# A change to a kernel

A Trainium2 kernel in raw Bass. Each change is traced through the code before it is run; then its result is given, and at the end why.

## The inputs

From the reference program:

~~~python
D_MODEL = 2048
BATCH = 1
SEQ = 256
DEPTH = 1
CHUNK = 64
HEAD_DIM = 64
N_Q_HEADS = 16
N_KV_HEADS = 4
Q_PER_KV = N_Q_HEADS // N_KV_HEADS
ATTN_WINDOW = 128
WIN_CHUNKS = ATTN_WINDOW // CHUNK
ATTN_WIDTH = N_Q_HEADS * HEAD_DIM
KV_WIDTH = N_KV_HEADS * HEAD_DIM
SGU_BLOCK = 128
SGU_GROUPS = 8
SGU_GROUP_DIM = 128
SGU_WIDTH = SGU_GROUPS * SGU_GROUP_DIM
SGU_OFFSET = ATTN_WIDTH + 2 * KV_WIDTH
IN_WIDTH = SGU_OFFSET + 2 * SGU_WIDTH
N_BRANCHES = 2
N_GROUPS = 4
EXPERTS_PER_GROUP = 8
N_EXPERTS = N_GROUPS * EXPERTS_PER_GROUP
TOP_K_IN_GROUP = 2
EXPERT_FF = 256
NORM_EPS = 1e-6
NEG_INF = -1e30
kernel_name = "hybrid_swa_sink_sgu_hmoe_block"
_drawn_inputs = setup_inputs
def setup_inputs(seed: int = 0) -> dict:
    key = jax.random.key(seed)
    ks = jax.random.split(key, 24)
    f32 = jnp.float32
    L, D = DEPTH, D_MODEL
    def nrm(k, shape, scale):
        return jax.random.normal(k, shape, f32) * scale
    return {
        "x": nrm(ks[0], (BATCH, SEQ, D), 1.0),
        "norm_mix_g": 1.0 + nrm(ks[1], (L, D), 0.02),
        "w_in": nrm(ks[2], (L, D, IN_WIDTH), D ** -0.5),
        "b_in": nrm(ks[3], (L, IN_WIDTH), 0.01),
        "attn_sinks": nrm(ks[4], (L, N_Q_HEADS), 0.5),
        "norm_v_g": 1.0 + nrm(ks[5], (L, SGU_WIDTH), 0.02),
        "w_spatial": nrm(ks[6], (L, SGU_GROUPS, SGU_BLOCK, SGU_BLOCK), SGU_BLOCK ** -0.5),
        "b_spatial": 1.0 + nrm(ks[7], (L, SGU_GROUPS, SGU_BLOCK), 0.1),
        "w_gate": nrm(ks[8], (L, D, N_BRANCHES * D), D ** -0.5),
        "b_gate": nrm(ks[9], (L, N_BRANCHES * D), 0.01),
        "w_branch_a": nrm(ks[10], (L, ATTN_WIDTH, D), ATTN_WIDTH ** -0.5),
        "w_branch_b": nrm(ks[11], (L, SGU_WIDTH, D), SGU_WIDTH ** -0.5),
        "w_out": nrm(ks[12], (L, D, D), D ** -0.5),
        "norm_ffn_g": 1.0 + nrm(ks[13], (L, D), 0.02),
        "w_router_group": nrm(ks[14], (L, D, N_GROUPS), D ** -0.5),
        "b_router_group": nrm(ks[15], (L, N_GROUPS), 0.01),
        "w_router_expert": nrm(ks[16], (L, D, N_EXPERTS), D ** -0.5),
        "b_router_expert": nrm(ks[17], (L, N_EXPERTS), 0.01),
        "w_e_gate": nrm(ks[18], (L, N_EXPERTS, D, EXPERT_FF), D ** -0.5),
        "w_e_up": nrm(ks[19], (L, N_EXPERTS, D, EXPERT_FF), D ** -0.5),
        "w_e_down": nrm(ks[20], (L, N_EXPERTS, EXPERT_FF, D), EXPERT_FF ** -0.5),
        "norm_final_g": 1.0 + nrm(ks[21], (D,), 0.02),
    }
def setup_inputs(seed=0):
    import zlib
    import numpy as np
    out = dict(_drawn_inputs(seed))
    spreads = {}
    factors = {'attn_sinks': 8.0,
     'b_gate': 7.261,
     'b_router_group': 43.125,
     'norm_final_g': 7.633,
     'b_in': 3.54,
     'norm_v_g': 3.661,
     'b_router_expert': 3.764}
    for name, (base, spread) in spreads.items():
        noise = np.random.default_rng([zlib.crc32(name.encode()), seed]).standard_normal(out[name].shape)
        drawn = base * np.exp(spread * noise) if base else spread * noise
        out[name] = __import__('jax').numpy.asarray(drawn.astype(out[name].dtype))
    for name, factor in factors.items():
        out[name] = (out[name] * factor).astype(out[name].dtype)
    return out
~~~

## The kernel

This version passes the check below. Parts that the changes do not touch are left out, as marked.

~~~python
from contextlib import ExitStack
import concourse.bass as bass
from concourse import mybir
F32 = mybir.dt.float32
F32R = mybir.dt.float32r
I32 = mybir.dt.int32
U32 = mybir.dt.uint32
ALU = mybir.AluOpType
ACT = mybir.ActivationFunctionType
AX_X = mybir.AxisListType.X
P = 128
KB = 1024
CHUNK, HEAD, Q_PER_KV = 64, 64, 4
COLS = 512
PIECE = 2048
# ... lines 16 to 22 stand in the diff
    def __init__(self, eng, sem, base=0):
        self.eng, self.sem, self.base, self.n = eng, sem, base, 0
# ... lines 25 to 32 left out
def build_trunk(nc, a, out):
    T, D = a["x"].shape[1], a["x"].shape[2]
    TT, KT = T // P, D // P
# ... lines 36 to 38 left out
    NKV = NH // Q_PER_KV
# ... lines 40 to 46 left out
    EPG = NE // NG
    FF = a["w_e_gate"].shape[3]
    NR = NG + NE
    A1, A2 = 3, IN_W // COLS - 3
    NC = D // COLS
    C_ROUND0 = A1 + A2
    D_ROUND0 = C_ROUND0 + 3 * NC
    DENSE = ROUND * (D_ROUND0 + NC)
    NP = EPG // 2
# ... lines 56 to 58 left out
    with ExitStack() as ctx:
# ... lines 60 to 62 left out
        def at(name, kb, shape, dt=F32):
            nbytes = 4
            for n in shape[1:]:
                nbytes *= n
            assert kb * KB + nbytes <= room, name
            return nc.alloc_sbuf_tensor_at(name, shape, dt, offset=base + int(kb * KB))
        def sem(name):
            return ctx.enter_context(nc.semaphore(name))
        bank = [ctx.enter_context(nc.psum_tensor(f"bank{i}", [P, COLS], F32)) for i in range(8)]
# ... lines 72 to 77 left out
        whi = [at(f"whi{s}", kb, [P, PIECE], F32R) for s, kb in enumerate((16, 24))]
        wlo = [at(f"wlo{s}", kb, [P, PIECE], F32R) for s, kb in enumerate((32, 40))]
# ... lines 80 to 90 stand in the diff
        sq0 = at("sq0", 168, [P, D])
        proj = at("proj", 128, [P, TT, IN_W])
        merged = at("merged", 128, [P, TT, D])
        sga = at("sga", 144, [P, TT, COLS])
# ... lines 95 to 101 left out
        selp = at("selp", 176, [P, TT, NP + 1, CAP], F32R)
        sel = at("sel", 178.5, [P, TT, P])
        selT = at("selT", 179.5, [P, T], F32R)
        p2 = at("p2", 180.5, [P, NP, P])
        hid = at("hid", 182.5, [P, FF])
# ... lines 107 to 114 stand in the diff
        hg_lo = [at(f"hg_lo{t}", 128 + 8 * t, [P, D], F32R) for t in range(TT)]
        hgt = at("hgt", 180, [P, COLS])
        xT_f = at("xT_f", 64, [P, KT, P])
        f_gu = at("f_gu", 144, [P, 2, KT, FF])
# ... lines 119 to 128 left out
        before = at("before", 193, [P, P])
# ... lines 130 to 197 left out
        over = rsmall("over", [P, TT, NM])
# ... lines 199 to 205 left out
        cw = at("cw", 197, [P, NP, 16])
        w_left = at("w_left", 198, [P, TT, NG, EPG])
# ... lines 208 to 215 stand in the diff
        hi_made, lo_made, piece_used = sem("hi_made"), sem("lo_made"), sem("piece_used")
# ... lines 217 to 239 left out
        left_made, left_full, ctl_made = sem("left_made"), sem("left_full"), sem("ctl_made")
# ... lines 241 to 249 stand in the diff
        f_hT_made, f_dn_full, f_added, w_left_made = sem("f_hT_made"), sem("f_dn_full"), sem("f_added"), sem("w_left_made")
        scat_full, added = sem("scat_full"), sem("added")
# ... lines 252 to 255 left out
        def await_used(eng, n):
            eng.wait_ge(piece_used, n + (DENSE_PARTS + 1))
        def await_chunk(eng, t, full, n, last_piece):
            if t == 0:
                eng.wait_ge(full, n + 1)
            else:
                await_used(eng, last_piece)
        OUT_BANKS = (2, 3, 4, 5)
# ... lines 264 to 289 stand in the diff
            return w[0].rearrange("(k p) (c n) -> p k c n", p=P, n=COLS)
        w_in_v, w_gate_v, w_out_v = chunked(a["w_in"]), chunked(a["w_gate"]), chunked(a["w_out"])
        w_a_v, w_b_v = chunked(a["w_branch_a"]), chunked(a["w_branch_b"])
        b_in_v = a["b_in"].rearrange("a (c n) -> a c n", n=COLS)
        b_gate_v = a["b_gate"].rearrange("a (c n) -> a c n", n=COLS)
        wg_v = a["w_e_gate"][0].rearrange("e (p k) f -> e p k f", p=P)
        wu_v = a["w_e_up"][0].rearrange("e (p k) f -> e p k f", p=P)
        wd_v = a["w_e_down"][0].rearrange("e (k p) d -> e p k d", p=P)
# ... lines 298 to 300 left out
        def _(sp):
# ... lines 302 to 346 left out
            sp.dma_start(wr[:, :, 0:NG], a["w_router_group"][0].rearrange("(k p) n -> p k n", p=P)).then_inc(wr_in, 16)
# ... lines 348 to 361 stand in the diff
                if n == 1:
                    sp.wait_ge(mT_lo_made, 2 * NC)
                    sp.wait_ge(acc_free, 2 * (A1 + A2 + NC) + 2)
                    sp.wait_ge(gb_free, 2 * NC + 2)
# ... lines 366 to 437 stand in the diff
            more = sp.value_load(ctl[0:1, 0:1], min_val=0, max_val=1)
            with sp.If(more == 1):
                sp.wait_ge(added, 8 * NG)
                for t in range(TT):
                    with sp.Fori(0, NE) as e:
                        sp.wait_ge(f_added, 4 * e + (4 * NE * t + 4))
                        sp.dma_start(f_gu[:, 0, :, :], wg_v[e, :, :, :]).then_inc(f_in, 16)
                        sp.dma_start(f_gu[:, 1, :, :], wu_v[e, :, :, :]).then_inc(f_in, 16)
                        sp.dma_start(f_dn[:], wd_v[e, :, :, :]).then_inc(f_in, 16)
            for u in range(2 * TT):
                t, h = divmod(u, 2)
                cols = slice(h * D // 2, (h + 1) * D // 2)
# ... lines 450 to 472 left out
        def _(act):
# ... lines 474 to 615 left out
            def residual_turned(n):
                for t in range(TT):
                    act.wait_ge(hT_h_full, 2 * n + t + 1)
                    act.activation(hT[:, :, t * P:(t + 1) * P], bank[2 + t][:].rearrange("p (k t) -> p k t", k=4),
                                   ACT.Copy).then_inc(hT_h_made, 1)
            with act.Fori(1, NC) as n:
                dense_hi(n + D_ROUND0, 0)
                dense_hi(n + D_ROUND0, 1)
                for t in range(TT):
                    act.wait_ge(acc_free, 2 * (A1 + A2 + NC) + 2 * n + t + 1)
                    act.wait_ge(hT_h_made, 2 * n)
                    act.activation(h_chunk[:, t, :], resid[:, t, bass.ds(n * COLS - COLS, COLS)],
                                   ACT.Copy).then_inc(h_chunk_made, 1)
                residual_squares(n - 1)
# ... lines 630 to 663 stand in the diff
                act.wait_ge(g_sum_made, EPG * i + j + 1)
                for h in range(2):
                    rows = slice(h * CAP, (h + 1) * CAP)
                    act.activation(s_act[rows, :], g_sum[:], ACT.Silu,
# ... lines 668 to 716 stand in the diff
# ... lines 717 to 745 left out
        def _(dve):
# ... lines 747 to 1014 left out
            with dve.Fori(2, NC) as n:
# ... lines 1016 to 1018 left out
                for k in range(1, ROUND):
# ... lines 1020 to 1031 stand in the diff
            dve.wait_ge(sq_h_made, TT * NC + 1)
            dve.tensor_reduce(ssq[:, 2 * TT:3 * TT], ssq_h[:], AX_X, ALU.add).then_inc(ssq_made, TT)
            inverse_mean(2, D)
# ... lines 1035 to 1097 left out
            def pick_pairs(i):
                for t in range(TT):
                    for r in range(NP + 1):
                        dve.tensor_scalar(selp[:, t, r, :], slot_one[:, 0:CAP],
                                          pos[:, t, bass.ds(NP * i + (NG + r % NP), 1)],
                                          None, ALU.is_equal).then_inc(selp_made, 1)
            def pick(i):
                for t in range(TT):
# ... lines 1106 to 1115 stand in the diff
            order.link(dve.reciprocal(gval[:], gsum[:]))
            dve.wait_ge(ee_made, 1)
            order.link(dve.tensor_scalar(es1[:], ee[:], 1.0, None, ALU.add))
# ... lines 1119 to 1129 left out
            gathered_v(0, 5)
            for t in range(TT):
                n = 2 * TT + t
# ... lines 1133 to 1141 stand in the diff
                dve.tensor_tensor(g_sum[:], bank[j % 2][0:CAP, 0:FF], g_low[:], ALU.add).then_inc(g_sum_made, 1)
            def hidden(i, j):
# ... lines 1144 to 1149 stand in the diff
                src = bank[7][:, 0:16 * NP].rearrange("p (r n) -> p r n", r=NP)
                dve.tensor_copy(cw[0:CAP, :, 0:n], src[0:CAP, :, 0:n]).then_inc(cw_made, 1)
                dve.tensor_copy(cw[CAP:P, 1:NP, 0:n], src[CAP:P, 0:NP - 1, 0:n]).then_inc(cw_made, 1)
                dve.tensor_copy(cw[CAP:P, 0:1, 0:n], src[CAP:P, NP - 1:NP, 0:n]).then_inc(cw_made, 1)
                dve.wait_ge(cw_made, 3 * i + 3)
                for r in range(NP):
                    dve.tensor_scalar(p2[:, r, :], slot_one[:], cw[:, r, bass.ds(i + (EPG + 1), 1)], None,
                                      ALU.is_equal).then_inc(p2_made, 1)
            def find_left():
                dve.wait_ge(left_full, 1)
                order.link(dve.tensor_scalar(ctlf[:], bank[7][:, 256:257], 0.5, None, ALU.is_gt))
                dve.tensor_copy(ctl[:], ctlf[:]).then_inc(ctl_made, 1)
            def output_lo(i):
                for b in range(NC):
                    dve.wait_ge(o_hi_made, 4 * i + b + 1)
                    cols = slice(b * COLS, (b + 1) * COLS)
                    dve.tensor_tensor(o_lo[:, cols], bank[2 + b][:], o_hi[:, cols], ALU.subtract).then_inc(o_lo_made, 1)
            def add(i, units, order):
                for u in units:
                    dst, b, t = order[u]
                    dve.wait_ge(scat_full, 8 * i + u + 1)
                    h = resid[:, t, b * COLS:(b + 1) * COLS]
                    dve.tensor_tensor(h, bank[dst][:], h, ALU.add).then_inc(added, 1)
# ... lines 1173 to 1209 stand in the diff
            def output_rows(t):
                n = 3 * TT + t
                dve.wait_ge(rstd_made, n + 1)
                for h in range(2):
                    cols = slice(h * D // 2, (h + 1) * D // 2)
                    dve.scalar_tensor_tensor(out=y_out[:, t, cols], in0=resid[:, t, cols], scalar=rstd[:, n:n + 1],
                                             in1=gfin[:, cols], op0=ALU.mult, op1=ALU.mult).then_inc(y_made, 1)
# ... lines 1217 to 1253 left out
        def _(pe):
            def three(o, x_hi, x_lo, w_hi, w_lo, start, stop):
                pe.matmul(o, x_hi, w_hi, start=start, stop=False)
                pe.matmul(o, x_lo, w_hi, start=False, stop=False)
                return pe.matmul(o, x_hi, w_lo, start=False, stop=stop)
# ... lines 1259 to 1452 left out
            for t in range(TT):
                pe.wait_ge(acc_free, 2 * (A1 + A2 + NC) + 2 + 2 * (NC - 1) + t + 1)
# ... lines 1455 to 1461 stand in the diff
            pe.matmul(bank[3][:, 0:NM], before[:], member[:, 1, :], start=True, stop=False)
# ... lines 1463 to 1481 stand in the diff
                pe.wait_ge(hid_made, EPG * i + j + 1)
                for f in range(2):
# ... lines 1484 to 1517 stand in the diff
                                       selp[:, t, r:r + 2, :].rearrange("p r s -> p (r s)").bitcast(F32), ca[:, t, :],
                                       start=(t == 0), stop=(t == TT - 1))
                mm.then_inc(cw_full, 1)
            def count_left():
                pe.wait_ge(left_made, 1)
                pe.wait_ge(cw_made, 3)
                pe.matmul(bank[7][:, 256:257], ones[:], left[:, 0:1], start=True, stop=False)
                pe.matmul(bank[7][:, 256:257], ones[:], left[:, 1:2], start=False, stop=True).then_inc(left_full, 1)
            def scatter(i, units, order):
                for u in units:
                    dst, b, t = order[u]
                    cols, tok = slice(b * COLS, (b + 1) * COLS), slice(t * P, (t + 1) * P)
                    pe.wait_ge(o_lo_made, 4 * i + max(b, dst - 2 if dst in OUT_BANKS else 0) + 1)
                    pe.matmul(bank[dst][:], selT[:, tok], o_hi[:, cols], start=True, stop=False)
                    pe.matmul(bank[dst][:], selT[:, tok], o_lo[:, cols], start=False, stop=True).then_inc(scat_full, 1)
            def group_t(i, after_another, another_follows):
# ... lines 1534 to 1558 stand in the diff
                        pe.wait_ge(sel_made, TT * i + TT)
                        if after_another:
                            pe.wait_ge(added, 8 * i)
                        else:
                            pe.wait_ge(ctl_made, 1)
# ... lines 1564 to 1599 stand in the diff
# ... lines 1600 to 1602 left out
            with pe.If(more == 1):
                pe.wait_ge(added, 8 * NG)
                for t in range(TT):
                    if t:
                        pe.wait_ge(f_added, 4 * NE * t + 4)
                    for k4 in range(4):
                        if k4 > 1:
                            pe.wait_ge(f_xT_made, 4 * t + k4 - 1)
                        for k in range(4):
                            cols = slice((4 * k4 + k) * P, (4 * k4 + k + 1) * P)
# ... lines 1613 to 1652 left out
~~~

## The check

Each version is built for the chip and then run in the instruction-level simulator with its race detector on. The run must end, and the outputs must be finite and agree with the reference within bounds. A version can fail by a data race, a semaphore race, a deadlock, NaN or inf, wrong values, a read of memory that it has not written, or a refusal by the build. The simulator fills memory that was never written with NaN and refuses most reads of bytes that still belong to an earlier tile.

## Change 1, to the kernel above

~~~diff
--- before.py
+++ after.py
@@ -16,7 +16,7 @@
 ROUND = 4
 EPS = 1e-6
 DENSE_RAW, DENSE_PARTS = 4, 2
-ROW = 6
+RING = 12
 CAP = 64
 LOWEST = -3.0e38
 class Chain:
@@ -80,11 +80,13 @@
         actT_hi = at("actT_hi", 64, [P, KT, T], F32R)
         actT_lo = at("actT_lo", 80, [P, KT, T], F32R)
         raw = at("raw", 96, [P, DENSE_RAW, PIECE])
-        o_hi = at("o_hi", 112, [P, D], F32R)
-        o_lo = at("o_lo", 120, [P, D], F32R)
-        xe = at("xe", 64, [P, KT, NP, 2, CAP], F32R)
-        slot = [at(f"slot{q}", kb, [P, PIECE]) for q, kb in enumerate((96, 104, 144, 152, 160, 168))]
-        extra = [at(f"extra{n}", kb, [P, PIECE]) for n, kb in enumerate((112, 120))]
+        xe = at("xe", 64, [P, KT, NP, CAP])
+        slot = [at(f"slot{q}", kb, [P, PIECE])
+                for q, kb in enumerate((144, 152, 160, 168, 96, 104, 112, 120, 32, 40, 80, 88))]
+        d_hi = at("d_hi", 16, [P, PIECE], F32R)
+        d_lo = at("d_lo", 24, [P, PIECE], F32R)
+        o_hi = at("o_hi", 16, [P, D], F32R)
+        o_lo = at("o_lo", 24, [P, D], F32R)
         x0 = at("x0", 128, [P, TT, D])
         xs0 = at("xs0", 144, [P, 4 * TT, KT // 4, P])
         g_rows = at("g_rows", 160, [2 * KT, P])
@@ -107,8 +109,10 @@
         s_act = at("s_act", 183.5, [P, FF])
         g_low = at("g_low", 184.5, [CAP, FF])
         g_sum = at("g_sum", 185.5, [CAP, FF])
-        hT_e = at("hT_e", 186.5, [P, 2, P])
-        gfin = at("gfin", 80, [P, D])
+        hT_0 = at("hT_0", 186.5, [P, P])
+        hT_hi = at("hT_hi", 187, [P, P], F32R)
+        hT_lo = at("hT_lo", 187.5, [P, P], F32R)
+        gfin = at("gfin", 72, [P, D])
         y_out = at("y_out", 48, [P, TT, D])
         sq2 = at("sq2", 128, [P, D])
         hg_hi = [at(f"hg_hi{t}", 48 + 8 * t, [P, D], F32R) for t in range(TT)]
@@ -208,8 +212,7 @@
         x_in = [sem(f"x_in{n}") for n in range(2 * TT)]
         g_in, gv_in, wsp_in, bs_in, sink_in = (sem(n) for n in ("g_in", "gv_in", "wsp_in", "bs_in", "sink_in"))
         raw_in = [sem(f"raw_in{s}") for s in range(DENSE_RAW)]
-        slot_in = [sem(f"slot_in{q}") for q in range(ROW)]
-        extra_in = [sem(f"extra_in{n}") for n in range(2)]
+        slot_in = [sem(f"slot_in{q}") for q in range(RING)]
         bias_a_in, bias_b_in = sem("bias_a_in"), sem("bias_b_in")
         resid_in, g2_in, wr_in, br_in, gf_in = (sem(n) for n in ("resid_in", "g2_in", "wr_in", "br_in", "gf_in"))
         out_done = sem("out_done")
@@ -241,9 +244,9 @@
         selp_made, sel_made, selT_full, selT_made = sem("selp_made"), sem("sel_made"), sem("selT_full"), sem("selT_made")
         xe_full, xe_by_act, xe_by_dve = sem("xe_full"), sem("xe_by_act"), sem("xe_by_dve")
         cw_full, cw_made, p2_made = sem("cw_full"), sem("cw_made"), sem("p2_made")
-        e_hi, e_lo, gu_used, d_used = sem("e_hi"), sem("e_lo"), sem("gu_used"), sem("d_used")
+        d_hi_made, d_lo_made, gu_used, d0_used, d1_used = (sem(n) for n in ("d_hi_made", "d_lo_made", "gu_used", "d0_used", "d1_used"))
         g_low_made, g_sum_made, silu_made, hid_made = sem("g_low_made"), sem("g_sum_made"), sem("silu_made"), sem("hid_made")
-        hT_full, hT_made = sem("hT_full"), sem("hT_made")
+        hT_full, hT_made, hT_lo_made = sem("hT_full"), sem("hT_made"), sem("hT_lo_made")
         o_full, o_hi_made, o_lo_made = sem("o_full"), sem("o_hi_made"), sem("o_lo_made")
         f_in, f_xT_full, f_xT_made, f_gu_full = sem("f_in"), sem("f_xT_full"), sem("f_xT_made"), sem("f_gu_full")
         f_silu_made, f_hid_made, f_hT_full = sem("f_silu_made"), sem("f_hid_made"), sem("f_hT_full")
@@ -264,26 +267,17 @@
         SCATTER = [(2, 0, 0), (3, 0, 1), (4, 1, 0), (5, 1, 1), (6, 2, 0), (7, 2, 1), (6, 3, 0), (7, 3, 1)]
         SCATTER_LAST = [(6, 0, 0), (7, 1, 0), (0, 2, 0), (1, 3, 0), (2, 0, 1), (3, 1, 1), (4, 2, 1), (5, 3, 1)]
         def gate_up_at(j, k4):
-            return 2 + k4 if j == 0 else (0, 1, 3, 4)[k4]
+            return k4 if j == 0 else 6 * j - 2 + (0, 1, 3, 4)[k4]
         def down_at(j, f):
-            return (j + 1, (2, 5)[f]) if j + 1 < EPG else (EPG, f)
-        def place(i, j, q):
-            first = isinstance(i, int) and i == 0
-            if first and j == 1 and q in (2, 3):
-                return extra[q - 2], extra_in[q - 2], 16 if q == 2 else 32
-            if q in (0, 1):
-                count = 240 * i + (32 * j if j < EPG else 240)
-            elif q in (2, 5):
-                count = 144 * i + 32 + 16 * j
-            else:
-                count = 256 * i + 32 * (j + 1)
-            if q in (2, 3) and not (first and j == 0):
-                count = count - (16 if q == 2 else 32)
-            return slot[q], slot_in[q], count
-        def hi_count(i, j, k4):
+            return 6 * EPG - 2 + f if j == EPG - 1 else 6 * j + 4 + (2, 5)[f]
+        PIECES = 6 * EPG
+        DOWNS = [down_at(j, f) for j in range(EPG) for f in range(2)]
+        assert PIECES % RING == 0
+        def arrived(i, n):
+            sizes = [16 if m in DOWNS else 32 for m in range(n % RING, PIECES, RING)]
+            return sum(sizes) * i + sum(sizes[:n // RING + 1])
+        def gu_count(i, j, k4):
             return 4 * EPG * i + 4 * j + k4
-        def down_count(i, j, f):
-            return 2 * EPG * i + 2 * j + f
         x_v = a["x"].rearrange("b (t p) d -> p (b t) d", p=P)
         out_v = out.rearrange("b (t p) d -> p (b t) d", p=P)
         def chunked(w):
@@ -348,14 +342,14 @@
             sp.dma_start(wr[:, :, NG:NR], a["w_router_expert"][0].rearrange("(k p) n -> p k n", p=P)).then_inc(wr_in, 16)
             with sp.Fori(1, NC) as n:
                 load_c(n)
-            def load_gate_up(i, j, k4, e):
-                dst, arrived, _ = place(i, j, gate_up_at(j, k4))
+            def load_gate_up(j, k4, e):
+                n = gate_up_at(j, k4) % RING
                 for h in range(2):
-                    sp.dma_start(dst[:, h * KB:(h + 1) * KB].rearrange("p (k f) -> p k f", f=FF),
-                                 (wg_v, wu_v)[h][e + j, :, 4 * k4:4 * k4 + 4, :]).then_inc(arrived, 16)
-            def load_down(i, j, f, e):
-                dst, arrived, _ = place(i, *down_at(j, f))
-                sp.dma_start(dst[:], wd_v[e + j, :, f, :]).then_inc(arrived, 16)
+                    sp.dma_start(slot[n][:, h * KB:(h + 1) * KB].rearrange("p (k f) -> p k f", f=FF),
+                                 (wg_v, wu_v)[h][e + j, :, 4 * k4:4 * k4 + 4, :]).then_inc(slot_in[n], 16)
+            def load_down(j, f, e):
+                n = down_at(j, f) % RING
+                sp.dma_start(slot[n][:], wd_v[e + j, :, f, :]).then_inc(slot_in[n], 16)
             load_round(D_ROUND0, full(w_out_v, 0))
             for n in range(1, NC):
                 load_round(D_ROUND0 + n, full(w_out_v, n))
@@ -366,72 +360,82 @@
                     sp.dma_start(br[:, 0:NG], wide(a["b_router_group"])).then_inc(br_in, 16)
                     sp.dma_start(br[:, NG:NR], wide(a["b_router_expert"])).then_inc(br_in, 16)
                 if n < 3:
-                    load_gate_up(0, 0, 2 * n - 2, 0)
-                    load_gate_up(0, 0, 2 * n - 1, 0)
-            for k4 in range(2):
-                sp.wait_ge(lo_made, DENSE_RAW + DENSE - ROUND + k4 + 1)
-                load_gate_up(0, 1, k4, 0)
-            sp.wait_ge(lo_made, DENSE_RAW + DENSE - ROUND + 3)
-            load_down(0, 0, 0, 0)
-            sp.wait_ge(lo_made, DENSE_RAW + DENSE)
-            load_gate_up(0, 1, 2, 0)
-            def after_lo(i, j, k4):
-                sp.wait_ge(e_lo, hi_count(i, j, k4) + 1)
+                    load_gate_up(0, 2 * n - 2, 0)
+                    load_gate_up(0, 2 * n - 1, 0)
+            def after_raw(k):
+                sp.wait_ge(lo_made, DENSE_RAW + DENSE - ROUND + k + 1)
+            after_raw(0)
+            load_gate_up(1, 0, 0)
+            after_raw(1)
+            load_gate_up(1, 1, 0)
+            after_raw(2)
+            load_down(0, 0, 0)
+            after_raw(3)
+            load_gate_up(1, 2, 0)
+            await_used(sp, DENSE - 2)
+            load_gate_up(1, 3, 0)
+            await_used(sp, DENSE - 1)
+            load_down(0, 1, 0)
+            load_gate_up(2, 0, 0)
+            load_gate_up(2, 1, 0)
+            def after_gate_up(i, j, k4):
+                sp.wait_ge(gu_used, gu_count(i, j, k4) + 1)
             def after_down(i, j, f):
-                sp.wait_ge(d_used, down_count(i, j, f) + 1)
-            def load_row(i, j, e):
-                first = isinstance(i, int) and i == 0
-                if j == 0:
-                    after_down(i - 1, EPG - 2, 0)
-                    load_gate_up(i, 0, 0, e)
-                    after_lo(i - 1, EPG - 1, 2)
-                    load_gate_up(i, 0, 1, e)
-                    after_lo(i - 1, EPG - 1, 3)
-                    load_gate_up(i, 0, 2, e)
-                    after_down(i - 1, EPG - 2, 1)
-                    load_gate_up(i, 0, 3, e)
-                elif j == 1:
-                    if not first:
-                        after_down(i - 1, EPG - 1, 0)
-                        load_gate_up(i, 1, 0, e)
-                        after_down(i - 1, EPG - 1, 1)
-                        load_gate_up(i, 1, 1, e)
-                        after_lo(i, 0, 0)
-                        load_down(i, 0, 0, e)
-                        after_lo(i, 0, 1)
-                        load_gate_up(i, 1, 2, e)
-                    after_lo(i, 0, 2)
-                    load_gate_up(i, 1, 3, e)
-                    after_lo(i, 0, 3)
-                    load_down(i, 0, 1, e)
-                elif j < EPG:
-                    after_lo(i, j - 1, 0)
-                    load_gate_up(i, j, 0, e)
-                    after_lo(i, j - 1, 1)
-                    load_gate_up(i, j, 1, e)
-                    if first and j == 2:
-                        after_lo(i, 0, 0)
-                    else:
-                        after_down(i, j - 2, 0)
-                    load_down(i, j - 1, 0, e)
-                    if first and j == 2:
-                        after_lo(i, 0, 1)
-                    else:
-                        after_lo(i, j - 1, 2)
-                    load_gate_up(i, j, 2, e)
-                    after_lo(i, j - 1, 3)
-                    load_gate_up(i, j, 3, e)
-                    after_down(i, j - 2, 1)
-                    load_down(i, j - 1, 1, e)
-                else:
-                    for f in range(2):
-                        after_lo(i, EPG - 1, f)
-                        load_down(i, EPG - 1, f, e)
-            for j in range(1, EPG + 1):
-                load_row(0, j, 0)
+                sp.wait_ge((d0_used, d_lo_made)[f], EPG * i + j + 1)
+            def load_first(i, e):
+                after_down(i - 1, EPG - 3, 0)
+                load_gate_up(0, 0, e)
+                after_gate_up(i - 1, EPG - 2, 2)
+                load_gate_up(0, 1, e)
+                after_gate_up(i - 1, EPG - 2, 3)
+                load_gate_up(0, 2, e)
+                after_down(i - 1, EPG - 3, 1)
+                load_gate_up(0, 3, e)
+                after_gate_up(i - 1, EPG - 1, 0)
+                load_gate_up(1, 0, e)
+                after_gate_up(i - 1, EPG - 1, 1)
+                load_gate_up(1, 1, e)
+                after_down(i - 1, EPG - 2, 0)
+                load_down(0, 0, e)
+                after_gate_up(i - 1, EPG - 1, 2)
+                load_gate_up(1, 2, e)
+                after_gate_up(i - 1, EPG - 1, 3)
+                load_gate_up(1, 3, e)
+                after_down(i - 1, EPG - 2, 1)
+                load_down(0, 1, e)
+                after_down(i - 1, EPG - 1, 0)
+                load_gate_up(2, 0, e)
+                after_down(i - 1, EPG - 1, 1)
+                load_gate_up(2, 1, e)
+            def load_rest(i, e):
+                after_gate_up(i, 0, 0)
+                load_down(1, 0, e)
+                after_gate_up(i, 0, 1)
+                load_gate_up(2, 2, e)
+                after_gate_up(i, 0, 2)
+                load_gate_up(2, 3, e)
+                after_gate_up(i, 0, 3)
+                load_down(1, 1, e)
+                for j in range(3, EPG):
+                    after_gate_up(i, j - 2, 0)
+                    load_gate_up(j, 0, e)
+                    after_gate_up(i, j - 2, 1)
+                    load_gate_up(j, 1, e)
+                    after_down(i, j - 3, 0)
+                    load_down(j - 1, 0, e)
+                    after_gate_up(i, j - 2, 2)
+                    load_gate_up(j, 2, e)
+                    after_gate_up(i, j - 2, 3)
+                    load_gate_up(j, 3, e)
+                    after_down(i, j - 3, 1)
+                    load_down(j - 1, 1, e)
+                for f in range(2):
+                    after_gate_up(i, EPG - 2, f)
+                    load_down(EPG - 1, f, e)
+            load_rest(0, 0)
             with sp.Fori(1, NG) as i:
-                for j in range(EPG + 1):
-                    load_row(i, j, i * EPG)
+                load_first(i, i * EPG)
+                load_rest(i, i * EPG)
             sp.wait_ge(gu_used, 4 * EPG * NG)
             sp.dma_start(gfin[:], wide(a["norm_final_g"].rearrange("(a n) -> a n", a=1))).then_inc(gf_in, 16)
             sp.wait_ge(ctl_made, 1)
@@ -630,34 +634,30 @@
                 dense_hi(n + D_ROUND0, 2)
                 residual_turned(n - 1)
                 dense_hi(n + D_ROUND0, 3)
-            def expert_hi(i, j, k4):
-                n = hi_count(i, j, k4)
-                if isinstance(i, int) and i == 0 and j == 0 and k4 < 2:
-                    await_used(act, DENSE - 2 + k4)
-                else:
-                    act.wait_ge(gu_used, n - 1)
-                src, arrived, count = place(i, j, gate_up_at(j, k4))
-                act.wait_ge(arrived, count)
-                act.activation(whi[k4 % 2][:], src[:], ACT.Copy).then_inc(e_hi, 1)
-            expert_hi(0, 0, 0)
+            def down_hi(i, j):
+                if j:
+                    act.wait_ge(d1_used, EPG * i + j)
+                elif not (isinstance(i, int) and i == 0):
+                    act.wait_ge(scat_full, 8 * i)
+                n = down_at(j, 1)
+                act.wait_ge(slot_in[n % RING], arrived(i, n))
+                act.activation(d_hi[:], slot[n % RING][:], ACT.Copy).then_inc(d_hi_made, 1)
             bring_table(ACT.Sqrt)
             residual_turned(NC - 1)
             residual_squares(NC - 1)
             root(2)
-            expert_hi(0, 0, 1)
             act.wait_ge(gmax_made, 1)
             for t in range(TT):
                 act.activation(gexp[:, t, :], gl8[:, t, 0:NG], ACT.Exp, bias=ngm[:, t:t + 1],
                                accum_out=gsum[:, t:t + 1]).then_inc(gexp_made, 1)
             act.wait_ge(ed_made, 1)
             act.activation(ee[:], ed[:], ACT.Exp).then_inc(ee_made, 1)
-            def gathered_a(i, kt):
-                act.wait_ge(xe_full, KT * i + kt + 1)
-                act.activation(xe[:, kt, :, :, :].rearrange("p r h s -> p h r s"),
-                               bank[6 + kt % 2][:].rearrange("p (h r s) -> p h r s", h=2, r=NP),
+            def gathered_a(i, q):
+                act.wait_ge(xe_full, KT // 2 * i + q + 1)
+                act.activation(xe[:, 2 * q:2 * q + 2, :, :].rearrange("p k r s -> p (k r s)"), bank[6 + q % 2][:],
                                ACT.Copy).then_inc(xe_by_act, 1)
             def gate_low(i, j):
-                act.wait_ge(gu_used, hi_count(i, j, 3) + 1)
+                act.wait_ge(gu_used, gu_count(i, j, 3) + 1)
                 act.activation(g_low[:], bank[j % 2][CAP:P, 0:FF], ACT.Copy).then_inc(g_low_made, 1)
             def silu(i, j):
                 act.wait_ge(cw_made, 3 * i + 3)
@@ -668,49 +668,45 @@
                                    scale=cw[0:CAP, j // 2, EPG:EPG + 1]).then_inc(silu_made, 1)
             def hidden_turned(i, j):
                 act.wait_ge(hT_full, EPG * i + j + 1)
-                act.activation(hT_e[:], bank[j % 2][:, 0:2 * P].rearrange("p (a b) -> p a b", a=2),
-                               ACT.Copy).then_inc(hT_made, 1)
+                act.activation(hT_0[:], bank[j % 2][:, 0:P], ACT.Copy).then_inc(hT_made, 1)
+                if j:
+                    act.wait_ge(d1_used, EPG * i + j)
+                act.activation(hT_hi[:], bank[j % 2][:, P:2 * P], ACT.Copy).then_inc(hT_made, 1)
             def output_hi(i):
                 for b in range(NC):
                     if b < 3:
                         act.wait_ge(o_full, 3 * i + b + 1)
                     else:
-                        act.wait_ge(d_used, down_count(i, EPG - 1, 1) + 1)
+                        act.wait_ge(d1_used, EPG * i + EPG)
                     act.activation(o_hi[:, b * COLS:(b + 1) * COLS], bank[2 + b][:], ACT.Copy).then_inc(o_hi_made, 1)
             def group_a(i, after_another, another_follows):
                 if after_another:
                     output_hi(i - 1)
-                for j in range(EPG):
-                    expert_hi(i, j, 2)
-                    if j:
-                        hidden_turned(i, j - 1)
-                    expert_hi(i, j, 3)
-                    if j < EPG - 1:
-                        expert_hi(i, j + 1, 0)
-                        gate_low(i, j)
-                        expert_hi(i, j + 1, 1)
-                        silu(i, j)
+                for j in range(EPG - 1):
+                    gate_low(i, j)
+                    silu(i, j)
                     if j == 1:
                         act.wait_ge(selT_full, i + 1)
                         act.activation(selT[:], bank[6][:, 0:T], ACT.Copy).then_inc(selT_made, 1)
-                if another_follows:
-                    expert_hi(i + 1, 0, 0)
-                gate_low(i, EPG - 1)
+                    hidden_turned(i, j)
+                    down_hi(i, j)
+                last = EPG - 1
+                gate_low(i, last)
                 if another_follows:
                     gathered_a(i + 1, 0)
-                silu(i, EPG - 1)
+                silu(i, last)
                 if another_follows:
                     gathered_a(i + 1, 2)
-                    expert_hi(i + 1, 0, 1)
-                hidden_turned(i, EPG - 1)
+                hidden_turned(i, last)
+                down_hi(i, last)
                 if another_follows:
-                    for kt in range(4, KT, 2):
-                        gathered_a(i + 1, kt)
+                    gathered_a(i + 1, 4)
+                    gathered_a(i + 1, 6)
                 else:
                     output_hi(i)
             bring_table(ACT.Silu)
-            for kt in range(0, KT, 2):
-                gathered_a(0, kt)
+            for q in range(0, KT // 2, 2):
+                gathered_a(0, q)
             group_a(0, False, True)
             with act.Fori(1, NG - 1) as i:
                 group_a(i, True, True)
@@ -1020,12 +1016,10 @@
                     dense_lo(n + D_ROUND0, k)
                     if k == 2:
                         gained(n - 2)
-            def expert_lo(i, j, k4):
-                dve.wait_ge(e_hi, hi_count(i, j, k4) + 1)
-                dve.tensor_tensor(wlo[k4 % 2][:], place(i, j, gate_up_at(j, k4))[0][:], whi[k4 % 2][:],
-                                  ALU.subtract).then_inc(e_lo, 1)
+            def down_lo(i, j):
+                dve.wait_ge(d_hi_made, EPG * i + j + 1)
+                dve.tensor_tensor(d_lo[:], slot[down_at(j, 1) % RING][:], d_hi[:], ALU.subtract).then_inc(d_lo_made, 1)
             gained(NC - 2)
-            expert_lo(0, 0, 0)
             evac_out(NC - 1)
             gained(NC - 1)
             add_logits(NC - 2)
@@ -1106,10 +1100,10 @@
                     dve.tensor_scalar(sel[:, t, :], slot_one[:], pos[:, t, bass.ds(i, 1)], None,
                                       ALU.is_equal).then_inc(sel_made, 1)
             pick_pairs(0)
-            def gathered_v(i, kt):
-                dve.wait_ge(xe_full, KT * i + kt + 1)
-                dve.tensor_copy(xe[:, kt, :, :, :].rearrange("p r h s -> p h r s"),
-                                bank[6 + kt % 2][:].rearrange("p (h r s) -> p h r s", h=2, r=NP)).then_inc(xe_by_dve, 1)
+            def gathered_v(i, q):
+                dve.wait_ge(xe_full, KT // 2 * i + q + 1)
+                dve.tensor_copy(xe[:, 2 * q:2 * q + 2, :, :].rearrange("p k r s -> p (k r s)"),
+                                bank[6 + q % 2][:]).then_inc(xe_by_dve, 1)
             gathered_v(0, 1)
             dve.tensor_scalar(left[:], kept[:], -1.0, 1.0, ALU.mult, ALU.add).then_inc(left_made, 1)
             dve.wait_ge(gexp_made, TT)
@@ -1133,9 +1127,7 @@
                 dve.tensor_scalar(ca[:, t, 0:EPG], ca[:, t, 0:EPG], rstd[:, n:n + 1], None, ALU.mult).then_inc(ca_made, 1)
                 dve.tensor_copy(ca[:, t, EPG:EPG + 1], rstd[:, n:n + 1]).then_inc(ca_made, 1)
                 dve.tensor_copy(ca[:, t, EPG + 1:EPG + 1 + NG], pos[:, t, 0:NG]).then_inc(ca_made, 1)
-            for kt in range(7, KT, 2):
-                gathered_v(0, kt)
-            expert_lo(0, 0, 1)
+            gathered_v(0, 7)
             pick(0)
             def gate_sum(i, j):
                 dve.wait_ge(g_low_made, EPG * i + j + 1)
@@ -1144,6 +1136,9 @@
                 dve.wait_ge(silu_made, 2 * EPG * i + 2 * j + 2)
                 dve.scalar_tensor_tensor(out=hid[:], in0=bank[j % 2][:, FF:2 * FF], scalar=cw[:, j // 2, j:j + 1],
                                          in1=s_act[:], op0=ALU.mult, op1=ALU.mult).then_inc(hid_made, 1)
+            def hidden_lo(i, j):
+                dve.wait_ge(hT_made, 2 * EPG * i + 2 * j + 2)
+                dve.tensor_tensor(hT_lo[:], bank[j % 2][:, P:2 * P], hT_hi[:], ALU.subtract).then_inc(hT_lo_made, 1)
             def weights(i):
                 dve.wait_ge(cw_full, i + 1)
                 n = EPG + 1 + NG
@@ -1173,37 +1168,32 @@
             def group_v(i, after_another, another_follows):
                 if after_another:
                     output_lo(i - 1)
-                for j in range(EPG):
-                    expert_lo(i, j, 2)
-                    if j == 0:
-                        weights(i)
-                        if not after_another:
-                            find_left()
-                    expert_lo(i, j, 3)
-                    if j == 0 and after_another:
-                        add(i - 1, range(0, 6), SCATTER)
-                    if j < EPG - 1:
-                        expert_lo(i, j + 1, 0)
-                        gate_sum(i, j)
-                        expert_lo(i, j + 1, 1)
-                        hidden(i, j)
-                    if j == 0 and after_another:
-                        add(i - 1, range(6, 8), SCATTER)
+                weights(i)
+                if after_another:
+                    add(i - 1, range(8), SCATTER)
+                else:
+                    find_left()
+                for j in range(EPG - 1):
+                    gate_sum(i, j)
+                    hidden(i, j)
                     if j == 1 and another_follows:
                         dve.wait_ge(selT_full, i + 1)
                         pick(i + 1)
                         pick_pairs(i + 1)
-                if another_follows:
-                    expert_lo(i + 1, 0, 0)
-                gate_sum(i, EPG - 1)
+                    hidden_lo(i, j)
+                    down_lo(i, j)
+                last = EPG - 1
+                gate_sum(i, last)
                 if another_follows:
                     gathered_v(i + 1, 1)
-                hidden(i, EPG - 1)
+                hidden(i, last)
                 if another_follows:
                     gathered_v(i + 1, 3)
-                    expert_lo(i + 1, 0, 1)
-                    for kt in range(5, KT, 2):
-                        gathered_v(i + 1, kt)
+                hidden_lo(i, last)
+                down_lo(i, last)
+                if another_follows:
+                    gathered_v(i + 1, 5)
+                    gathered_v(i + 1, 7)
                 else:
                     output_lo(i)
                     add(i, range(8), SCATTER_LAST)
@@ -1455,7 +1445,6 @@
                 turn_residual(t, resid, (NC - 1) * COLS)
             pe.wait_ge(lgs_made, 2 * NC)
             route(NC - 1)
-            pe.wait_ge(e_lo, 1)
             keep_clock(24, whi[0][:, 0:COLS], bank[5][:])
             pe.wait_ge(member_made, TT * NG)
             pe.matmul(bank[2][:, 0:NM], before[:], member[:, 0, :], start=True, stop=True).then_inc(rank_full, 1)
@@ -1463,19 +1452,22 @@
             pe.matmul(bank[3][:, 0:NM], ones[:], member[:, 0, :], start=False, stop=True).then_inc(rank_full, 1)
             keep_clock(8, whi[0][:, 0:COLS], bank[5][:])
             def gate_up(i, j, k4):
-                n, s, r, dst = hi_count(i, j, k4), k4 % 2, j // 2, bank[j % 2]
-                if k4 == 0 and not (isinstance(i, int) and i == 0 and j < 2):
-                    pe.wait_ge(hT_made, EPG * i + j - 1)
+                n, r, dst = gate_up_at(j, k4), j // 2, bank[j % 2]
+                if k4 == 0 and j > 1:
+                    pe.wait_ge(hT_made, 2 * EPG * i + 2 * j - 2)
+                    pe.wait_ge(hT_lo_made, EPG * i + j - 1)
+                elif k4 == 0 and not (isinstance(i, int) and i == 0):
+                    pe.wait_ge(hT_made, 2 * EPG * i + 2 * j - 2)
+                    pe.wait_ge(hT_lo_made, EPG * i + j - 1)
                 if j == 0:
-                    pe.wait_ge(xe_by_act, KT // 2 * i + 2 * k4 + 2)
-                    pe.wait_ge(xe_by_dve, KT // 2 * i + 2 * k4 + 2)
-                pe.wait_ge(e_lo, n + 1)
+                    pe.wait_ge(xe_by_act, KT // 4 * i + k4 + 1)
+                    pe.wait_ge(xe_by_dve, KT // 4 * i + k4 + 1)
+                pe.wait_ge(slot_in[n % RING], arrived(i, n))
+                w = slot[n % RING][:].rearrange("p (u k f) -> p u k f", u=2, k=4)
                 for k in range(4):
-                    kt = 4 * k4 + k
-                    x = xe[:, kt, r, :, :].rearrange("p h s -> p (h s)")
-                    for part in (whi, wlo):
-                        mm = pe.matmul(dst[:], x, part[s][:].rearrange("p (u k f) -> p u k f", u=2, k=4)[:, :, k, :],
-                                       start=(kt == 0 and part is whi), stop=(kt == KT - 1 and part is wlo))
+                    kt, h = 4 * k4 + k, k % 2
+                    mm = pe.matmul(dst[h * CAP:(h + 1) * CAP, :], xe[:, kt, r, :], w[:, :, k, :],
+                                   start=kt < 2, stop=kt >= KT - 2)
                 mm.then_inc(gu_used, 1)
             def turn_hidden(i, j):
                 pe.wait_ge(p2_made, NP * i + j // 2 + 1)
@@ -1484,34 +1476,44 @@
                     mm = pe.matmul(bank[j % 2][:, f * P:(f + 1) * P], hid[:, f * P:(f + 1) * P], p2[:, j // 2, :],
                                    start=True, stop=True)
                 mm.then_inc(hT_full, 1)
-            def down(i, j, f, blocks):
+            def down_0(i, j, blocks):
+                n = down_at(j, 0)
                 if blocks[0] == 0:
-                    pe.wait_ge(hT_made, EPG * i + j + 1)
-                src, arrived, count = place(i, *down_at(j, f))
+                    pe.wait_ge(hT_made, 2 * EPG * i + 2 * j + 1)
+                    pe.wait_ge(slot_in[n % RING], arrived(i, n))
+                for b in blocks:
+                    mm = pe.matmul(bank[2 + b][:], hT_0[:], slot[n % RING][:, b * COLS:(b + 1) * COLS],
+                                   start=(j == 0), stop=False)
+                if blocks[-1] == NC - 1:
+                    mm.then_inc(d0_used, 1)
+            def down_1(i, j, blocks):
                 if blocks[0] == 0:
-                    pe.wait_ge(arrived, count)
-                last = j == EPG - 1 and f == 1
+                    pe.wait_ge(hT_lo_made, EPG * i + j + 1)
+                    pe.wait_ge(d_lo_made, EPG * i + j + 1)
+                last = j == EPG - 1
                 for b in blocks:
-                    mm = pe.matmul(bank[2 + b][:], hT_e[:, f, :], src[:, b * COLS:(b + 1) * COLS],
-                                   start=(j == 0 and f == 0), stop=last)
+                    cols = slice(b * COLS, (b + 1) * COLS)
+                    mm = three(bank[2 + b][:], hT_hi[:], hT_lo[:], d_hi[:, cols], d_lo[:, cols], False, last)
                     if last and b < 3:
                         mm.then_inc(o_full, 1)
                 if blocks[-1] == NC - 1:
-                    mm.then_inc(d_used, 1)
-            def gather(i, kts):
+                    mm.then_inc(d1_used, 1)
+            def gather(i, qs):
                 pe.wait_ge(selp_made, TT * (NP + 1) * i + TT * (NP + 1))
-                for kt in kts:
-                    if kt > 1:
-                        pe.wait_ge(xe_by_dve if kt % 2 else xe_by_act, KT // 2 * i + kt // 2)
-                    for h, part in enumerate((hg_hi, hg_lo)):
+                for q in qs:
+                    if q > 1:
+                        pe.wait_ge(xe_by_dve if q % 2 else xe_by_act, KT // 4 * i + q // 2)
+                    for h in range(2):
+                        kt = 2 * q + h
                         for t in range(TT):
-                            mm = pe.matmul(bank[6 + kt % 2][:, h * 256:(h + 1) * 256], part[t][:, kt * P:(kt + 1) * P],
-                                           selp[:, t, 0:NP, :].rearrange("p r s -> p (r s)"),
-                                           start=(t == 0), stop=(t == TT - 1))
+                            for part in (hg_hi, hg_lo):
+                                mm = pe.matmul(bank[6 + q % 2][:, h * 256:(h + 1) * 256], part[t][:, kt * P:(kt + 1) * P],
+                                               selp[:, t, 0:NP, :].rearrange("p r s -> p (r s)"),
+                                               start=(t == 0 and part is hg_hi), stop=(t == TT - 1 and part is hg_lo))
                     mm.then_inc(xe_full, 1)
             def gather_weights(i):
                 pe.wait_ge(ca_made, 3 * TT)
-                pe.wait_ge(xe_by_dve, KT // 2 * i + KT // 2)
+                pe.wait_ge(xe_by_dve, KT // 4 * i + KT // 4)
                 for r in range(NP):
                     for t in range(TT):
                         mm = pe.matmul(bank[7][:, 16 * r:16 * r + EPG + 1 + NG],
@@ -1534,25 +1536,24 @@
                 gate_up(i, 0, 0)
                 gather_weights(i)
                 gate_up(i, 0, 1)
-                if not after_another:
-                    count_left()
                 if after_another:
                     pe.wait_ge(selT_made, i)
                     scatter(i - 1, range(0, 4), SCATTER)
+                else:
+                    count_left()
                 gate_up(i, 0, 2)
                 if after_another:
                     pe.wait_ge(cw_made, 3 * i + 3)
-                    pe.wait_ge(xe_by_act, KT // 2 * i + KT // 2)
+                    pe.wait_ge(xe_by_act, KT // 4 * i + KT // 4)
                     scatter(i - 1, range(4, 6), SCATTER)
                 gate_up(i, 0, 3)
+                if after_another:
+                    pe.wait_ge(added, 8 * (i - 1) + 6)
+                    scatter(i - 1, range(6, 8), SCATTER)
                 for j in range(1, EPG):
                     gate_up(i, j, 0)
-                    if j == 1:
-                        if after_another:
-                            pe.wait_ge(added, 8 * (i - 1) + 6)
-                            scatter(i - 1, range(6, 8), SCATTER)
-                    else:
-                        down(i, j - 2, 1, (2, 3))
+                    if j > 1:
+                        down_1(i, j - 2, (2, 3))
                     turn_hidden(i, j - 1)
                     gate_up(i, j, 1)
                     if j == 1:
@@ -1564,36 +1565,34 @@
                         for t in range(TT):
                             mm = pe.transpose(bank[6][:, t * P:(t + 1) * P], sel[:, t, :], ident[:])
                         mm.then_inc(selT_full, 1)
-                    down(i, j - 1, 0, (0, 1))
+                    down_0(i, j - 1, (0, 1))
                     gate_up(i, j, 2)
-                    down(i, j - 1, 0, (2, 3))
+                    down_0(i, j - 1, (2, 3))
                     gate_up(i, j, 3)
-                    down(i, j - 1, 1, (0, 1))
+                    down_1(i, j - 1, (0, 1))
                 last = EPG - 1
                 if another_follows:
                     pe.wait_ge(selT_made, i + 1)
                     gather(i + 1, range(0, 2))
-                down(i, last - 1, 1, (2, 3))
+                down_1(i, last - 1, (2, 3))
                 if another_follows:
-                    gather(i + 1, range(2, 4))
+                    gather(i + 1, range(2, 3))
                 turn_hidden(i, last)
                 if another_follows:
-                    gather(i + 1, range(4, 7))
-                down(i, last, 0, (0, 1))
+                    gather(i + 1, range(3, 5))
+                down_0(i, last, (0, 1))
                 if another_follows:
-                    gather(i + 1, range(7, 10))
-                down(i, last, 0, (2, 3))
+                    gather(i + 1, range(5, 6))
+                down_0(i, last, (2, 3))
                 if another_follows:
-                    gather(i + 1, range(10, 13))
-                down(i, last, 1, (0, 1))
-                if another_follows:
-                    gather(i + 1, range(13, 16))
-                down(i, last, 1, (2, 3))
+                    gather(i + 1, range(6, 8))
+                down_1(i, last, (0, 1))
+                down_1(i, last, (2, 3))
                 if not another_follows:
                     pe.wait_ge(selT_made, i + 1)
                     scatter(i, range(8), SCATTER_LAST)
             pe.wait_ge(hg_made, TT * NC + 1)
-            gather(0, range(KT))
+            gather(0, range(KT // 2))
             group_t(0, False, True)
             with pe.Fori(1, NG - 1) as i:
                 group_t(i, True, True)
~~~

### Trace

1. Hunks, in order.
- `ROW` becomes `RING = 12`.
- `xe` shrinks to 16 KiB at 64..80. Twelve slots at 144,152,160,168,96,104,112,120,32,40,80,88. `d_hi`/`o_hi` share 16..24 and `d_lo`/`o_lo` share 24..32.
- `hT_e` becomes `hT_0`, `hT_hi`, `hT_lo` (186.5..188); `gfin` moves to 72.
- Semaphores: twelve `slot_in`, plus `d_hi_made`, `d_lo_made`, `d0_used`, `d1_used`, `hT_lo_made`; `e_hi`, `e_lo`, `d_used`, `extra_in` go.
- Piece numbering and `arrived` are rewritten; SP loads follow the ring.
- ACT and DVE no longer split gate/up weights; they split down half f=1 and its activations.
- Gather uses two `kt` per bank (`q`), summing hi and lo in PSUM.
- PE: gate/up in F32 into two partition halves; `down_0` in F32, `down_1` by `three`; the `e_lo` wait goes; scatter and gather are re-spaced.

2. Numbering, EPG=8. Gate/up: j=0 gives 0..3; j=1 gives 4,5,7,8; j=2 gives 10,11,13,14; j=7 gives 40,41,43,44. `down_at(j,0)=6j+6`, `down_at(j,1)=6j+9`, and j=7 gives 46,47. All 48 are distinct, and 48 is a multiple of 12. Slot 0 holds 0,12,24,36: the first needs 32, and piece 12 (a down) raises that to 48. `arrived(0,12)` gives 48. Both halves of a gate/up load must land before its value is met.

3. First fill. Pieces 0..3 take 144..168, the same bytes as the old gate/up slots, in the same loop. `after_raw(0..3)` frees 96,104,112,120 for pieces 4,5,6,7. `await_used(sp, DENSE - 2)` precedes piece 8 at 32 (`wlo[0]`), and `DENSE - 1` precedes piece 9 at 40 (`wlo[1]`); the old `expert_hi` paired the same parities. Pieces 10,11 take 80..96, which is `actT_lo`, after the last dense piece is used. Other names in that range may stand in the omitted lines 95-101 and 119-128; none is visible.

4. Is any slot refilled early? Piece 12 waits for gate/up (0,0), piece 0. Piece 15 waits for (0,3), piece 3. Pieces 16,17,18,19,20,21 wait for 4,5,6,7,8,9: `after_gate_up(i, j - 2, ..)` and `after_down(i, j - 3, ..)` with j=3. Pieces 46,47 wait for (6,0),(6,1), which are 34,35. In `load_first`, piece 0 waits for down (5,0)=36, piece 3 for 39, piece 6 for 42, piece 9 for 45, pieces 10,11 for 46,47. Each predecessor is exactly twelve behind. For f=1, `d_lo_made` is the release: ACT read the slot before `d_hi_made`, and DVE read it after. PE never reads that piece.

5. Does a shared address get overwritten? `down_hi(0,0)` writes 16..24, formerly `whi[0]`, which `keep_clock` still reads on PE. ACT first passes `hidden_turned(0,0)`, waiting `hT_full` 1, later than both `keep_clock` calls on PE, where the Trainium skill (TensorE) gives matmuls completing in program order.
`output_hi` overwrites `d_hi` columns of block b after `o_full` 3i+b+1, or `d1_used` for b=3; only block b reads those columns, and the increment is on its third matmul. `o_lo` follows `o_hi_made`. In the next group `down_hi(i,0)` waits `scat_full` 8i, so all scatters have read `o_hi` and `o_lo`; `down_lo` follows through `d_hi_made`. No race.

6. Gather. The q order per bank is h=0 (start, three accumulates), then h=1. The second start clears the bank's bits, but the h=0 sum is already finished. q=2 waits `xe_by_act` 4i+1, q=3 waits `xe_by_dve` 4i+1. `gate_up(i,0,k4)` needs kt 4k4..4k4+3, that is q=2k4 and 2k4+1: counts 4i+k4+1 on both. `xe` of group i+1 is written after `xe_full`, which PE raises after gate_up(i,7,3).

7. Gate/up halves. Even k goes to partitions 0..63, odd to 64..127; `start=kt < 2` fires once per half. The Trainium skill (PSUM) says a start clears only the quadrants written, so kt=1 leaves kt=0 alone. The operands are F32 `[128,64]` and F32 `[128,2,256]`, one bank of 512. Start partition 64 is a legal column tile. `g_low` plus the low half yields the full gate, and `p2` folds both up halves as it folded hi/lo before, because silu is written to both row halves.

8. Bank reuse. `gate_up(i,j,0)`, j=2: `hT_made` 16i+2 and `hT_lo_made` 8i+1, so j=0 was evacuated by both engines. j=0, i=1: 14 and 7, meaning j=6 of group 0. j=1: 16 and 8. DVE's `hidden_lo` waits 2j+2 counts, so ACT has finished that bank before DVE reads it: no collision.

9. Activations. `hT_0` of j is rewritten after `hT_full` j+1; PE issues `turn_hidden(j)` after `down_0(j-1)`. `hT_hi` also waits `d1_used` 8i+j, and `hT_lo` follows `hT_made`. For j=0 the previous group's `down_1(7)` precedes the turn on PE. `hid`, `s_act`, `g_low` and `g_sum` are each reused only after their readers were awaited. Whether 187.5..188 is otherwise occupied lies in omitted lines.

10. Circular waits at the group end? PE gathers q0,q1, finishes `down_1(6)`, gathers q2 (needs ACT q0), then `turn_hidden(7)` needs `hid_made`. ACT runs gate_low, q0, silu, q2; DVE runs gate_sum, q1, hidden, q3. q3,q4 need DVE q1 and ACT q2; q5 needs DVE q3. q6 needs ACT q4, after `hidden_turned(7)` and `down_hi(7)`, whose `d1_used` 8i+7 is already met. q7 needs DVE q5, after `down_lo(7)`. Then `down_1(7)`. No cycle.
At the group start DVE does all eight adds before `gate_sum(i,0)`; PE's units 6,7 wait only `added` 8(i-1)+6 after gate_up(i,0,3), and `weights` needs only `gather_weights`, issued earlier. Open.

11. Scatter banks. Units 0..3 use banks 2..5; `down_0(i,0)` starts there after `added` 8i. Units 4,5 in banks 6,7 wait for `cw_made` and `xe_by_act` 4i+4. Group 0's `count_left` follows `cw_made` 3 and closes by `ctl_made`.

12. Removed `e_lo` wait. It guarded `whi[0]` being rewritten before `keep_clock`; now `whi[0]` keeps its dense contents, written long before. The preceding `acc_free` wait covers the last dense evacuation.

13. Tail. `gfin` at 72..80 lies in `xe`, loaded after `gu_used` 128, the last read of `xe`. `xT_f` at 64 takes 8 KiB, ending at 72. Slots 80 and 88 may still feed pieces 46,47, and `gfin` no longer touches them. Omitted placements such as `f_dn` cannot be checked.

14. Arithmetic. Gathered x is hi plus lo, multiplied in F32; `down_0` is F32; `down_1` keeps three products. Precision does not fall below the former scheme.

15. No fault follows from the printed lines. The riskiest access is `o_hi` over `d_hi`, closed by `act.wait_ge(scat_full, 8 * i)` and per-block `o_full`. The remaining doubt is unseen tiles near 80..96 and 187.5..188. The forecast is a pass.

Verdict before the run: it passes the check (chance of passing: 77 in 100).

### Result

The version passed the check. It also gave the right result on a Trainium2 chip.

## Why change 1 passed

A near version failed with a data race:

~~~text
RaceCondition: Single-core race (core 0)
WRITE(gfin_105) without proper synchronization with prior op WRITE(slot10_74) that updates slot_in10 to 448, but this WRITE only waited on slot_in10 >= 432. Both are SDMA packets (numbered per (queue, engine) ring, over the whole run, in the order their producers registered them): prior is packets on HWDGE queue of SP (qSPDynamicHW) engines 0,1,2,3,4,5,6,7,8,9,10,11,12,13,14,15 (#534 on engine 0); current is packets on HWDGE queue of SP (qSPDynamicHW) engines 0,1,2,3,4,5,6,7,8,9,10,11,12,13,14,15 (#536 on engine 0): same ring (engine 0), but no packet from #534 up to (not including) #536 carri [cut]
[cut]
~~~

From that version to this one:

~~~diff
--- before.py
+++ after.py
@@ -113,5 +113,5 @@
         hT_hi = at("hT_hi", 187, [P, P], F32R)
         hT_lo = at("hT_lo", 187.5, [P, P], F32R)
-        gfin = at("gfin", 80, [P, D])
+        gfin = at("gfin", 72, [P, D])
         y_out = at("y_out", 48, [P, TT, D])
         sq2 = at("sq2", 128, [P, D])
~~~

`gfin` was the easiest thing to break. It is loaded after `sp.wait_ge(gu_used, 4 * EPG * NG)`, which is 128: the last gate/up matmul, not the last down matmul. What that wait covers is `xe`, 64 to 80 KiB, whose last reader is `gate_up`. `gfin` at 72 takes 72 to 80, inside `xe`, so the wait is enough. `xT_f` ends at 72 and `y_out` at 64.

The near version put `gfin` at 80, the bytes of `slot[10]`. That slot holds pieces 10, 22, 34 and 46. The first three are gate/up pieces of 32 and piece 46 is `down_at(7, 0)`, of 16, so one group adds 112 and four groups 448. The message's two numbers match: the prior write raises `slot_in10` to 448, while only 432 had been awaited, the count of piece 34 in the last group. `gate_up` never waits for piece 46; only `down_0` does, and `gu_used` does not cover it. The two SP loads were therefore unordered, and the Trainium skill (DMA) says the same queue does not order them. In the kernel before this change 80 lay in the old 32 KiB `xe` (64 to 96), so the same wait protected it.

The trace in hindsight. The forecast was right. Step 13 decided it: `gfin` at 72 stays in `xe`, with slots 80 and 88 possibly still feeding pieces 46 and 47.

Step 3 is false in "Pieces 0..3 take 144..168": four 8 KiB slots take 144 to 176. Step 14 is false in "Precision does not fall below the former scheme": down f=1 used F32 `hT_e` and the F32 slot, and `three` now omits `hT_lo` times `d_lo`.

Steps 3, 9 and 13 met left-out lines on tile placement. The pass shows no conflict there on the paths that the simulator ran; tiles used only under `If(more == 1)`, such as `f_dn`, are covered only if that branch was taken. Step 15 ranked `o_hi` over `d_hi` as riskiest; its waits do hold.

To carry over. When a buffer ring is moved or grown, recheck every later tile that shares the new addresses: the wait before its load must cover the last load and read of those bytes, not just the tile that lay there before.
